# A change to a kernel

A Trainium2 kernel in Tile. Each change is traced through the code before it is run; then its result is given, and at the end why.

## The inputs

From the reference program:

~~~python
D_MODEL = 2048
BATCH = 1
SEQ = 256
DEPTH = 1
CHUNK = 64
HEAD_DIM = 128
MIX_WIDTH = D_MODEL
N_HEADS_FOX = MIX_WIDTH // (2 * HEAD_DIM)
N_HEADS_SB = MIX_WIDTH // (2 * HEAD_DIM)
WIDTH_FOX = N_HEADS_FOX * HEAD_DIM
WIDTH_SB = N_HEADS_SB * HEAD_DIM
IN_COLS = 3 * WIDTH_FOX + N_HEADS_FOX + 3 * WIDTH_SB
D_FF = ((8 * D_MODEL // 3 + 255) // 256) * 256
CONV_WIDTH = 3
Q_BLOCK = 128
EPS = 1e-6
kernel_name = "fox_stickbreak_hybrid_convffn"
_drawn_inputs = setup_inputs
def setup_inputs(seed: int = 0) -> dict:
    key = jax.random.key(seed)
    ks = jax.random.split(key, 14)
    nrm = jax.random.normal
    f32 = jnp.float32
    return {
        "x": nrm(ks[0], (BATCH, SEQ, D_MODEL), f32),
        "attn_norm": 1.0 + 0.02 * nrm(ks[1], (DEPTH, D_MODEL), f32),
        "w_in": nrm(ks[2], (DEPTH, D_MODEL, IN_COLS), f32) * D_MODEL ** -0.5,
        "b_forget": 3.0 + 0.5 * nrm(ks[3], (DEPTH, N_HEADS_FOX), f32),
        "q_norm": 1.0 + 0.02 * nrm(ks[4], (DEPTH, HEAD_DIM), f32),
        "k_norm": 1.0 + 0.02 * nrm(ks[5], (DEPTH, HEAD_DIM), f32),
        "out_norm_fox": 1.0 + 0.02 * nrm(ks[6], (DEPTH, WIDTH_FOX), f32),
        "out_norm_sb": 1.0 + 0.02 * nrm(ks[7], (DEPTH, WIDTH_SB), f32),
        "w_out": nrm(ks[8], (DEPTH, MIX_WIDTH, D_MODEL), f32) * MIX_WIDTH ** -0.5,
        "ffn_norm": 1.0 + 0.02 * nrm(ks[9], (DEPTH, D_MODEL), f32),
        "w_up": nrm(ks[10], (DEPTH, D_MODEL, 2 * D_FF), f32) * D_MODEL ** -0.5,
        "conv_w": nrm(ks[11], (DEPTH, CONV_WIDTH, 2 * D_FF), f32) * CONV_WIDTH ** -0.5,
        "conv_b": 0.02 * nrm(ks[12], (DEPTH, 2 * D_FF), f32),
        "w_down": nrm(ks[13], (DEPTH, D_FF, D_MODEL), f32) * D_FF ** -0.5,
    }
def setup_inputs(seed=0):
    import zlib
    import numpy as np
    out = dict(_drawn_inputs(seed))
    spreads = {}
    factors = {'q_norm': 6.291,
     'k_norm': 5.396,
     'out_norm_fox': 5.074,
     'out_norm_sb': 5.313,
     'ffn_norm': 4.844,
     'conv_b': 5.169}
    for name, (base, spread) in spreads.items():
        noise = np.random.default_rng([zlib.crc32(name.encode()), seed]).standard_normal(out[name].shape)
        drawn = base * np.exp(spread * noise) if base else spread * noise
        out[name] = __import__('jax').numpy.asarray(drawn.astype(out[name].dtype))
    for name, factor in factors.items():
        out[name] = (out[name] * factor).astype(out[name].dtype)
    return out
~~~

## The kernel

This version passes the check below.

~~~python
from collections import deque
from contextlib import ExitStack, nullcontext
import concourse.bass as bass
import concourse.tile as tile
from concourse import mybir
from concourse._compat import with_exitstack
F32 = mybir.dt.float32
F32R = mybir.dt.float32r
AF = mybir.ActivationFunctionType
ALU = mybir.AluOpType
AX = mybir.AxisListType
P = 128
D = 2048
S = 256
NT = S // P
KT = D // P
HD = 128
NH = 8
WF = NH * HD
IN_COLS = 6 * WF + NH
DFF = 5632
NFT = DFF // P
EPS = 1e-6
BIG = -1.0e30
QSCALE = HD ** -0.5
C_ID, C_TRI, C_ONE = (P * i for i in range(3))
C_ROW = 3 * P
R_A, R_B, R_C, R_01, R_2, R_3, R_H = 0, 1, 2, 3, 4, 5, 6
C_MF = C_ROW + R_H + NH
C_MS, C_NTRI, C_NONE = (C_MF + P * i for i in range(1, 4))
C_COLS = C_MF + 4 * P
AHEAD = 200
WINDOW = 2
FFN_PARTS = [(max(f, 0), f + 8) for f in range(-4, NFT - 4, 8)]
@with_exitstack
def hybrid_layer(
    ctx: ExitStack,
    tc: tile.TileContext,
    x: bass.AP,
    attn_norm: bass.AP,
    w_in: bass.AP,
    b_forget: bass.AP,
    q_norm: bass.AP,
    k_norm: bass.AP,
    out_norm_fox: bass.AP,
    out_norm_sb: bass.AP,
    w_out: bass.AP,
    ffn_norm: bass.AP,
    w_up: bass.AP,
    conv_w: bass.AP,
    conv_b: bass.AP,
    w_down: bass.AP,
    cst: bass.AP,
    out: bass.AP,
):
    nc = tc.nc
    act, dve = nc.scalar, nc.vector
    act.preload_act_table_set("natural_log_exp_and_others")
    xf = x.rearrange("b s d -> (b s) d")
    of = out.rearrange("b s d -> (b s) d")
    wi, wo, wu, wd = w_in[0], w_out[0], w_up[0], w_down[0]
    const = ctx.enter_context(tc.tile_pool(name="const", bufs=1))
    big = ctx.enter_context(tc.tile_pool(name="big", bufs=1))
    small = ctx.enter_context(tc.tile_pool(name="small", bufs=4))
    psa = ctx.enter_context(tc.tile_pool(name="psa", bufs=2, space=bass.MemoryType.PSUM))
    psb = ctx.enter_context(tc.tile_pool(name="psb", bufs=2, space=bass.MemoryType.PSUM))
    def f32(t):
        return t.bitcast(F32)
    NC2 = 2 * NFT
    cs = const.tile([P, C_MF], F32, name="cs")
    prow = const.tile([50, P], F32, name="prow")
    bf = const.tile([P, NH], F32, name="bf")
    x2 = big.tile([P, NT, D], F32, name="x2")
    xt = [x2[:, t, :] for t in range(NT)]
    xp = xf.rearrange("(t p) d -> p t d", p=P)
    def load_x(k, n):
        nc.sync.dma_start(x2[:, :, k * P : (k + n) * P], xp[:, :, k * P : (k + n) * P])
    with tc.high_priority(offset=AHEAD):
        load_x(0, 2)
        nc.sync.dma_start(cs[:, :P], cst[:, :P])
        nc.sync.dma_start(prow[:KT, :], attn_norm[0].rearrange("(n p) -> n p", p=P))
    ident = cs[:, C_ID : C_ID + P]
    tri = cs[:, C_TRI : C_TRI + P]
    tri_one = cs[:, C_TRI : C_TRI + 2 * P]
    ones = cs[:, C_ONE : C_ONE + P]
    def row(i):
        return cs[:, C_ROW + i : C_ROW + i + 1]
    def load_parameters(masks):
        r0 = KT
        for src, n in (
            (ffn_norm, KT), (out_norm_fox, NH), (out_norm_sb, NH), (q_norm, 1), (k_norm, 1)
        ):
            nc.sync.dma_start(prow[r0 : r0 + n, :], src[0].rearrange("(n p) -> n p", p=P))
            r0 += n
        nc.sync.dma_start(cs[:, P:], cst[:, P:C_MF])
        nc.sync.dma_start(masks, cst[:, C_MF:])
        nc.sync.dma_start(bf, b_forget.to_broadcast([P, NH]))
    def rsqrt(out_, ss, scale, n):
        a = small.tile([P, n], F32, name="rs_a", tag=f"rs_a{n}")
        y = small.tile([P, n], F32, name="rs_y", tag=f"rs_y{n}")
        u = small.tile([P, n], F32, name="rs_u", tag=f"rs_u{n}")
        dve.tensor_scalar(a, ss, scale, EPS, op0=ALU.mult, op1=ALU.add)
        act.activation(y, a, AF.Ln)
        act.activation(y, y, AF.Exp, scale=-0.5)
        dve.tensor_tensor(u, a, y, op=ALU.mult)
        dve.tensor_tensor(u, u, y, op=ALU.mult)
        dve.tensor_scalar(u, u, -0.5, 1.5, op0=ALU.mult, op1=ALU.add)
        dve.tensor_tensor(out_, y, u, op=ALU.mult)
    pcol = const.tile([P, 50], F32, name="pcol")
    ga = const.tile([P, KT], F32, name="ga")
    g_ffn = pcol[:, KT : 2 * KT]
    g_fox, g_sb = pcol[:, 2 * KT : 2 * KT + NH], pcol[:, 2 * KT + NH : 2 * KT + 2 * NH]
    g_q, g_k = pcol[:, 48:49], pcol[:, 49:50]
    def columns(dst, rows, n):
        pp = psb.tile([P, 512], F32, name="pp", tag="t")
        nc.tensor.transpose(pp[:, :n], rows, ident[:n, :n])
        dve.tensor_copy(dst, pp[:, :n])
    hT = big.tile([P, KT, 2, S], F32R, name="hT")
    def transposed_split(k, g):
        ps = psb.tile([P, 2, S], F32, name="ps_x", tag="t")
        for j in range(2):
            for t in range(NT):
                nc.tensor.transpose(
                    ps[:, j, t * P : (t + 1) * P], xt[t][:, (k + j) * P : (k + j + 1) * P], ident
                )
        for j in range(2):
            i = k + j
            act.activation(hT[:, i, 0, :], ps[:, j, :], AF.Identity, scale=g[:, i : i + 1])
            dve.scalar_tensor_tensor(
                hT[:, i, 1, :], ps[:, j, :], g[:, i : i + 1], f32(hT[:, i, 0, :]),
                op0=ALU.mult, op1=ALU.subtract,
            )
    def sums_of_squares(ss, c):
        for t in range(NT):
            junk = late.tile([P, 512], F32, name="junk", tag="raw", bufs=4)
            act.activation(junk, xt[t][:, c * 512 : (c + 1) * 512], AF.Square, accum_out=ss[:, t, c : c + 1])
    def token_factors(ss, n):
        rstd = const.tile([P, NT], F32, name=f"rstd{n}")
        ssum = small.tile([P, NT], F32, name="ssum", tag="ssum")
        dve.tensor_reduce(ssum, ss, axis=AX.X, op=ALU.add)
        rsqrt(rstd, ssum, 1.0 / D, NT)
        dg = []
        for t in range(NT):
            dg.append(small.tile([P, P], F32, name="dg", tag="dg", bufs=2))
            dve.tensor_scalar(dg[t], ident, rstd[:, t : t + 1], None, op0=ALU.mult)
        return rstd, dg
    def in_every_partition(dg, n, pool):
        R = pool.tile([P, S], F32, name=f"R{n}")
        pr = psb.tile([P, S], F32, name="pr", tag="t")
        for t in range(NT):
            nc.tensor.matmul(pr[:, t * P : (t + 1) * P], ones, dg[t], start=t == 0, stop=t == NT - 1)
        dve.tensor_copy(R, pr)
        return R
    waiting = deque()
    def step():
        for g in list(waiting)[:WINDOW]:
            if next(g, g) is g:
                waiting.remove(g)
    def finish():
        while waiting:
            step()
    def load(src, into=None):
        raw = into if into is not None else wraw.tile([P, 2048], F32, name="w_raw", tag="w_raw")
        a, b = src.shape[1:]
        nc.sync.dma_start(raw[:, : a * b].rearrange("p (a b) -> p a b", a=a), src)
        return raw
    def split(raw, a, b):
        hi = whi.tile([P, 2048], F32R, name="w_hi", tag="w_hi")
        lo = wlo.tile([P, 2048], F32R, name="w_lo", tag="w_lo")
        n = a * b
        act.copy(hi[:, :n], raw[:, :n])
        dve.tensor_tensor(lo[:, :n], raw[:, :n], f32(hi[:, :n]), op=ALU.subtract)
        return (
            hi[:, :n].rearrange("p (a b) -> p a b", a=a),
            lo[:, :n].rearrange("p (a b) -> p a b", a=a),
        )
    def weights(src, a, b):
        with tc.high_priority(offset=AHEAD):
            return split(load(src), a, b)
    def rows_of(w, k0, n, c0, cols):
        return w[k0 * P : (k0 + n) * P, c0 : c0 + cols].rearrange("(k p) c -> p k c", p=P)
    def in_three(accs, parts, n, lhs, starts, stops):
        hi, lo = parts
        order = [(i, l, hi) for i in range(n) for l in range(2)] + [(i, 0, lo) for i in range(n)]
        for j, (i, l, r) in enumerate(order):
            for t, o in enumerate(accs):
                nc.tensor.matmul(
                    o, lhs(i, l, t), r[:, i, :], start=starts and j == 0,
                    stop=stops and j == 3 * n - 1, skip_group_check=len(accs) == 1 and not starts,
                )
    def of_half(h, part, t):
        return h[:, part, t * P : (t + 1) * P]
    def token_major(lhs, w, k0, nk, c0, cols, pieces=None, before=None):
        acc = psa.tile([P, NT, 512], F32, name="acc", tag="acc")
        k = 0
        for n in pieces or [4] * (nk // 4):
            if before:
                before(k, n)
            parts = weights(rows_of(w, k0 + k, n, c0, cols), n, cols)
            in_three(
                [acc[:, t, :cols] for t in range(NT)], parts, n,
                lambda i, part, t: of_half(lhs(k + i), part, t), k == 0, k + n == nk,
            )
            k += n
            step()
        return acc
    def from_features(acc, parts, kh, n=8):
        hi, lo = parts
        for i0 in range(0, 8, n):
            for i in range(i0, i0 + n):
                k = 8 * kh + i
                for j in range(2):
                    nc.tensor.matmul(
                        acc[:, j, :], hi[:, i, j * P : (j + 1) * P],
                        hT[:, k].rearrange("p a b -> p (a b)"), start=k == 0, stop=False,
                    )
            for i in range(i0, i0 + n):
                k = 8 * kh + i
                for j in range(2):
                    nc.tensor.matmul(
                        acc[:, j, S:], lo[:, i, j * P : (j + 1) * P], hT[:, k, 0, :],
                        start=False, stop=k == KT - 1,
                    )
    def feature_major(w, c0, pool, tag):
        acc = pool.tile([P, 2, 512], F32, name="pu", tag=tag)
        for kh in range(2):
            from_features(acc, weights(rows_of(w, 8 * kh, 8, c0, 2 * P), 8, 2 * P), kh)
            step()
        return acc
    def summed(pool, acc, tag, **kw):
        t2 = pool.tile([P, 2, S], F32, name="t2", tag=tag, **kw)
        with tc.high_priority(offset=2 * AHEAD):
            act.copy(t2, acc[:, :, S:])
            dve.tensor_tensor(t2, acc[:, :, :S], t2, op=ALU.add)
        return t2
    with ExitStack() as actx:
        at = actx.enter_context(tc.tile_pool(name="at", bufs=1))
        pss = actx.enter_context(tc.tile_pool(name="pss", bufs=2, space=bass.MemoryType.PSUM))
        tmp = actx.enter_context(tc.tile_pool(name="tmp", bufs=2))
        wraw = actx.enter_context(tc.tile_pool(name="wraw", bufs=3))
        whi = actx.enter_context(tc.tile_pool(name="whi", bufs=2))
        wlo = actx.enter_context(tc.tile_pool(name="wlo", bufs=2))
        late = actx.enter_context(tc.tile_pool(name="late", bufs=1))
        def project(c0, cols, **kw):
            return token_major(lambda k: hT[:, k], wi, 0, KT, c0, cols, **kw)
        def scaled(dst, ps, t):
            act.activation(dst, ps, AF.Identity, scale=rstd1[:, t : t + 1])
        def to_heads(dst, rows, t, scale):
            ps = psb.tile([P, 4, P], F32, name="ps_h", tag="t")
            for h in range(4):
                nc.tensor.transpose(ps[:, h, :], rows[:, h * HD : (h + 1) * HD], ident)
            act.activation(dst[:, :, t * P : (t + 1) * P], ps, AF.Identity, scale=scale)
        def fox_rows(acc, dst, g):
            rows = []
            for t in range(NT):
                raw = late.tile([P, 512], F32, name="raw", tag="raw", bufs=4)
                scaled(raw, acc[:, t, :], t)
                rows.append(raw)
            for t in range(NT):
                raw = rows[t]
                r3 = raw.rearrange("p (h d) -> p h d", h=4)
                sq = late.tile([P, 512], F32, name="sq", tag="raw", bufs=4)
                dve.tensor_tensor(sq, raw, raw, op=ALU.mult)
                ss = small.tile([P, 4], F32, name="ss", tag="ss")
                dve.tensor_reduce(ss, sq.rearrange("p (h d) -> p h d", h=4), axis=AX.X, op=ALU.add)
                r = small.tile([P, 4], F32, name="r", tag="r")
                rsqrt(r, ss, 1.0 / HD, 4)
                dve.tensor_tensor(r3, r3, r.unsqueeze(2).to_broadcast([P, 4, HD]), op=ALU.mult)
            yield
            yield
            for t in range(NT):
                to_heads(dst, rows[t], t, g)
                yield
        oT = [late.tile([P, 2, S], F32R, name=f"oT{h}") for h in range(2 * NH - 4)]
        oT += [hT[:, KT - 4 + i] for i in range(4)]
        ssq = [late.tile([P, S], F32, name=f"ssq{i}") for i in range(2)]
        def attended(po, h, g, group):
            o = oT[group * NH + h]
            act.activation(o[:, 0, :], po, AF.Identity, scale=g[:, h : h + 1])
            dve.scalar_tensor_tensor(
                o[:, 1, :], po, g[:, h : h + 1], f32(o[:, 0, :]), op0=ALU.mult, op1=ALU.subtract
            )
            if h == 0:
                act.activation(ssq[group], po, AF.Square)
            else:
                sq = tmp.tile([P, S], F32, name="osq", tag="t1", bufs=3)
                act.activation(sq, po, AF.Square)
                dve.tensor_tensor(ssq[group], ssq[group], sq, op=ALU.add)
        def opening(k, n):
            if k % 4 and k > 2:
                return
            n = 2 if k < 4 else 4
            with tc.high_priority(offset=AHEAD):
                if k == 0:
                    columns(ga, prow[:KT, :], KT)
                else:
                    load_x(k, n)
                for j in range(k, k + n, 2):
                    transposed_split(j, ga)
        acc_q0 = project(0, 512, pieces=(2,) * 8, before=opening)
        masks = late.tile([P, 4 * P], F32, name="masks", tag="raw", bufs=4)
        load_parameters(masks)
        ss1 = const.tile([P, NT, 4], F32, name="ss1")
        for c in range(4):
            sums_of_squares(ss1, c)
        rstd1, dg1 = token_factors(ss1, 1)
        columns(pcol, prow, 50)
        identR = at.tile([P, P], F32R, name="identR")
        masksR = at.tile([P, 4 * P], F32R, name="masksR")
        dve.tensor_copy(identR, ident)
        dve.tensor_copy(masksR, masks)
        maskS, ntri = masksR[:, P : 2 * P], masksR[:, 2 * P :]
        mask2 = f32(masksR[:, :P]).unsqueeze(1).to_broadcast([P, 2, P])
        gq = const.tile([P, 1], F32, name="gq")
        dve.tensor_scalar(gq, g_q, QSCALE, None, op0=ALU.mult)
        def heads_tile(name):
            return at.tile([P, 4, S], F32, name=name, tag="qk", bufs=4)
        qT0 = heads_tile("qA0")
        waiting.append(fox_rows(acc_q0, qT0, gq))
        step()
        vA = at.tile([P, NT, WF], F32, name="vA")
        lf = at.tile([P, 2, NT, NH], F32, name="lf")[:, 0]
        for j in range(3):
            acc = project(2 * WF + 344 * j, 344)
            n = 344 if j < 2 else 336
            for t in range(NT):
                scaled(vA[:, t, 344 * j : 344 * j + n], acc[:, t, :n], t)
                if j == 2:
                    dve.scalar_tensor_tensor(
                        lf[:, t, :], acc[:, t, 336:344], rstd1[:, t : t + 1], bf,
                        op0=ALU.mult, op1=ALU.add,
                    )
        chi = at.tile([P, S], F32R, name="chi")
        cL = at.tile([P, S], F32R, name="cL")
        cR = at.tile([P, S], F32, name="cR")
        def gates():
            la = tmp.tile([P, NT, NH], F32, name="la", tag="la")
            act.activation(la, lf, AF.Abs)
            act.activation(la, la, AF.Exp, scale=-1.0)
            act.activation(la, la, AF.Ln, bias=1.0)
            dve.scalar_tensor_tensor(lf, lf, 0.0, la, op0=ALU.min, op1=ALU.subtract)
            lrep = tmp.tile([P, NT, 16, NH], F32, name="lrep", tag="t1", bufs=3)
            for t in range(NT):
                dve.tensor_copy(lrep[:, t], lf[:, t, :].unsqueeze(1).to_broadcast([P, 16, NH]))
            yield
            pc = psb.tile([P, 512], F32, name="pc", tag="t")
            l0 = lrep[:, 0].rearrange("p a b -> p (a b)")
            l1 = lrep[:, 1].rearrange("p a b -> p (a b)")
            nc.tensor.matmul(pc[:, :S], l0, tri_one, start=True, stop=False)
            nc.tensor.matmul(pc[:, P:S], l1, tri, start=False, stop=True)
            clo = tmp.tile([P, S], F32, name="clo", tag="t1", bufs=3)
            act.copy(chi, pc[:, :S])
            dve.tensor_tensor(clo, pc[:, :S], f32(chi), op=ALU.subtract)
            ct = tmp.tile([P, S], F32, name="ct", tag="t1", bufs=3)
            dve.tensor_scalar(ct, clo, row(R_B), row(R_C), op0=ALU.mult, op1=ALU.add)
            dve.scalar_tensor_tensor(cL, f32(chi), row(R_A), ct, op0=ALU.mult, op1=ALU.add)
            ct2 = tmp.tile([P, S], F32, name="ct2", tag="t1", bufs=3)
            dve.tensor_scalar(ct2, clo, row(R_3), row(R_01), op0=ALU.mult, op1=ALU.add)
            dve.scalar_tensor_tensor(cR, f32(chi), row(R_2), ct2, op0=ALU.mult, op1=ALU.add)
        waiting.append(gates())
        step()
        def fox_head(h, qT, kT, first):
            while any(g in waiting for g in first):
                yield
            cRh = tmp.tile([P, S], F32R, name="cRh", tag="cRh")
            dve.tensor_scalar(cRh, cR, row(R_H + h), None, op0=ALU.mult)
            yield
            ps = pss.tile([P, 3, P], F32, name="ps_s", tag="s")
            q, k = qT[:, h % 4, :], kT[:, h % 4, :]
            s0, s1 = ps[:, 0, :], ps[:, 1:3, :].rearrange("p a b -> p (a b)")
            nc.tensor.matmul(s0, q[:, :P], k[:, :P], start=True, stop=False)
            nc.tensor.matmul(s1, q[:, P:], k, start=False, stop=False)
            nc.tensor.matmul(s0, cL[:, :P], cRh[:, :P], start=False, stop=False)
            nc.tensor.matmul(s1, cL[:, P:], cRh, start=False, stop=True)
            diagonal = ps[:, 0::2, :]
            dve.tensor_tensor(diagonal, diagonal, mask2, op=ALU.add)
            nm = small.tile([P, NT], F32, name="nm", tag="nm")
            dve.tensor_reduce(nm[:, 0:1], s0, axis=AX.X, op=ALU.max, negate=True)
            dve.tensor_reduce(nm[:, 1:2], s1, axis=AX.X, op=ALU.max, negate=True)
            l = small.tile([P, NT], F32, name="l", tag="l")
            pr = tmp.tile([P, 3, P], F32, name="pr", tag="pr")
            p0, p1 = pr[:, 0, :], pr[:, 1:3, :].rearrange("p a b -> p (a b)")
            act.activation(p0, s0, AF.Exp, bias=nm[:, 0:1], accum_out=l[:, 0:1])
            act.activation(p1, s1, AF.Exp, bias=nm[:, 1:2], accum_out=l[:, 1:2])
            rl = small.tile([P, NT], F32, name="rl", tag="rl")
            dve.reciprocal(rl, l)
            dve.tensor_scalar(p0, p0, rl[:, 0:1], None, op0=ALU.mult)
            dve.tensor_scalar(p1, p1, rl[:, 1:2], None, op0=ALU.mult)
            yield
            yield
            pt = pss.tile([P, 3, P], F32, name="ps_p", tag="s")
            for i in range(3):
                nc.tensor.transpose(pt[:, i, :], pr[:, i, :], ident)
            pT = tmp.tile([P, 3, P], F32, name="pT", tag="pT")
            act.copy(pT, pt)
            yield
            po = psb.tile([P, S], F32, name="ps_o", tag="t")
            hs = slice(h * HD, (h + 1) * HD)
            nc.tensor.matmul(po, vA[:, 0, hs], pT[:, 0:2, :].rearrange("p a b -> p (a b)"), start=True, stop=False)
            nc.tensor.matmul(po[:, P:], vA[:, 1, hs], pT[:, 2, :], start=False, stop=True)
            attended(po, h, g_fox, 0)
        for half in range(2):
            if half:
                qT = heads_tile("qA1")
                waiting.append(fox_rows(project(512, 512), qT, gq))
                step()
            else:
                qT = qT0
            kT = heads_tile(f"kA{half}")
            waiting.append(fox_rows(project(WF + 512 * half, 512), kT, g_k))
            step()
            first = list(waiting)
            for h in range(4 * half, 4 * half + 4):
                waiting.append(fox_head(h, qT, kT, first))
        B0 = 3 * WF + NH
        R1 = in_every_partition(dg1, 1, at)
        R1q = at.tile([P, S], F32, name="R1q")
        dve.tensor_scalar(R1q, R1, QSCALE, None, op0=ALU.mult)
        def sb_heads(c0, scale, name):
            dst = heads_tile(name)
            for i in range(0, 4, 2):
                acc = feature_major(wi, c0 + i * P, psa, "acc")
                t2 = summed(tmp, acc, "t2", bufs=1)
                dve.tensor_tensor(
                    dst[:, i : i + 2, :], t2, scale.unsqueeze(1).to_broadcast([P, 2, S]), op=ALU.mult
                )
            return dst
        def sb_head(h, qT, kT, v):
            q, k = qT[:, h % 4, :], kT[:, h % 4, :]
            ps = pss.tile([P, 3, P], F32, name="ps_z", tag="s")
            z0, z1 = ps[:, 0:2, :].rearrange("p a b -> p (a b)"), ps[:, 2, :]
            zz = ps.rearrange("p a b -> p (a b)")
            mm = nc.tensor.matmul
            mm(z0, k[:, :P], q, start=True, stop=False)
            mm(z1, k[:, P:], q[:, P:], start=False, stop=False)
            mm(ps[:, 0, :], identR, maskS, start=False, stop=False)
            mm(z1, identR, maskS, start=False, stop=True)
            e = tmp.tile([P, 3 * P], F32, name="e", tag="pr")
            act.activation(e, zz, AF.Abs)
            act.activation(e, e, AF.Exp, scale=-1.0)
            act.activation(e, e, AF.Ln, bias=1.0)
            sp = tmp.tile([P, 3 * P], F32, name="sp", tag="sp", bufs=1)
            dve.scalar_tensor_tensor(sp, zz, 0.0, e, op0=ALU.max, op1=ALU.add)
            sps = tmp.tile([P, 2, 3 * P], F32R, name="sps", tag="sps")
            act.copy(sps[:, 0, :], sp)
            dve.tensor_tensor(sps[:, 1, :], sp, f32(sps[:, 0, :]), op=ALU.subtract)
            yield
            for i in range(2):
                s = sps[:, i, :]
                mm(z0, ntri[:, :P], s[:, : 2 * P], start=False, stop=False, skip_group_check=True)
                mm(ps[:, 1, :], ntri[:, P:], s[:, 2 * P :], start=False, stop=False, skip_group_check=True)
                mm(z1, ntri[:, :P], s[:, 2 * P :], start=False, stop=i == 1, skip_group_check=True)
            w = tmp.tile([P, 3, P], F32, name="w", tag="pT")
            act.activation(w, ps, AF.Exp)
            yield
            po = psb.tile([P, S], F32, name="ps_o", tag="t")
            hs = slice((h % 4) * HD, (h % 4 + 1) * HD)
            mm(po, v[:, 0, hs], w[:, 0:2, :].rearrange("p a b -> p (a b)"), start=True, stop=False)
            mm(po[:, P:], v[:, 1, hs], w[:, 2, :], start=False, stop=True)
            attended(po, h, g_sb, 1)
        for half in range(2):
            qT = sb_heads(B0 + 512 * half, R1q, f"qB{half}")
            kT = sb_heads(B0 + WF + 512 * half, R1, f"kB{half}")
            v = at.tile([P, NT, 512], F32, name=f"vB{half}", tag="vB", bufs=1)
            acc = project(B0 + 2 * WF + 512 * half, 512)
            for t in range(NT):
                scaled(v[:, t, :], acc[:, t, :], t)
            for h in range(4 * half, 4 * half + 4):
                waiting.append(sb_head(h, qT, kT, v))
        ss2 = const.tile([P, NT, 4], F32, name="ss2")
        def next_rows(c):
            for k in range(4 * c, 4 * c + 4, 2):
                transposed_split(k, g_ffn)
            yield
        for group in range(2):
            rg = const.tile([P, NT], F32, name=f"rg{group}")
            if group == 1:
                finish()
            for c in range(4):
                acc = token_major(lambda k: oT[group * NH + k], wo, group * NH, NH, 512 * c, 512)
                if c == 0:
                    pg = psb.tile([P, NT], F32, name="pg", tag="t")
                    for t in range(NT):
                        nc.tensor.matmul(
                            pg[:, t : t + 1], ssq[group][:, t * P : (t + 1) * P], ones[:, 0:1],
                            start=t == 0, stop=t == NT - 1,
                        )
                    rsqrt(rg, pg, 1.0 / WF, NT)
                for t in range(NT):
                    xs = xt[t][:, c * 512 : (c + 1) * 512]
                    dve.scalar_tensor_tensor(
                        xs, acc[:, t, :], rg[:, t : t + 1], xs, op0=ALU.mult, op1=ALU.add
                    )
                if group == 1:
                    sums_of_squares(ss2, c)
                    waiting.append(next_rows(c))
    rstd2, dg2 = token_factors(ss2, 2)
    ccol = const.tile([P, 4, NC2], F32, name="ccol")
    wlo = ctx.enter_context(tc.tile_pool(name="wlo2", bufs=3))
    whi = ctx.enter_context(tc.tile_pool(name="whi2", bufs=3))
    wraw = ctx.enter_context(tc.tile_pool(name="wraw2", bufs=4))
    wsum = ctx.enter_context(tc.tile_pool(name="wsum", bufs=1))
    ff = ctx.enter_context(tc.tile_pool(name="ff", bufs=2))
    fu = ctx.enter_context(tc.tile_pool(name="fu", bufs=1))
    psf = ctx.enter_context(tc.tile_pool(name="psf", bufs=2, space=bass.MemoryType.PSUM))
    crow = ff.tile([NC2, 4, P], F32, name="crow", tag="val", bufs=1)
    nc.sync.dma_start(crow[:, :3, :], conv_w[0].rearrange("w (n p) -> n w p", p=P))
    nc.sync.dma_start(crow[:, 3, :], conv_b[0].rearrange("(n p) -> n p", p=P))
    up = [fu.tile([P, 2, 2 + S], F32, name=f"up{i}") for i in range(2)]
    for u in up:
        dve.memset(u[:, :, 0:2], 0.0)
    tokens = []
    def parameters():
        tokens.append(in_every_partition(dg2, 2, const))
        pc = psb.tile([P, 4, NC2], F32, name="pcc", tag="t")
        for i in range(4):
            nc.tensor.transpose(pc[:, i, :], crow[:, i, :], ident[:NC2, :NC2])
        dve.tensor_copy(ccol, pc)
    steps = []
    def new_step(load, sums, prepare, matmuls, follow=None):
        steps.append((load, sums, prepare, matmuls, follow))
    class Part:
        def __init__(self, f_lo, f_hi):
            self.f_lo, self.f_hi = f_lo, f_hi
            self.pairs, self.gates, self.sums = [], [], []
            self.done = 0
    def convolved(ps, f0, tag, bufs):
        u = up[f0 // 2 % 2 ^ (f0 >= NFT)]
        yield
        t2 = ff.tile([P, 2, S], F32, name="t2", tag="t2")
        act.copy(t2, ps[:, :, S:])
        dve.tensor_tensor(t2, ps[:, :, :S], t2, op=ALU.add)
        R = tokens[0].unsqueeze(1).to_broadcast([P, 2, S])
        dve.tensor_tensor(u[:, :, 2:], t2, R, op=ALU.mult)
        yield
        yield
        a = ff.tile([P, 2, S], F32, name=tag, tag=tag, bufs=bufs)
        taps = [ff.tile([P, 2, S], F32, name="tap", tag="t2") for _ in range(2)]
        for j in range(2):
            f = f0 + j
            act.activation(
                a[:, j, :], u[:, j, 2:], AF.Identity,
                scale=ccol[:, 2, f : f + 1], bias=ccol[:, 3, f : f + 1],
            )
        for w in range(2):
            for j in range(2):
                f = f0 + j
                act.activation(
                    taps[w][:, j, :], u[:, j, w : w + S], AF.Copy, scale=ccol[:, w, f : f + 1]
                )
        yield
        for tap in taps:
            dve.tensor_tensor(a, a, tap, op=ALU.add)
        return a
    def gate_follows(part, ps, f0):
        a = yield from convolved(ps, f0, "gate", 4)
        yield
        act.activation(a, a, AF.Silu)
        part.gates.append(a)
    T5, S2, S4, T7 = (0, 1), (1, 1), (1, 0), (0, 0)
    def val_follows(part, ps, f0):
        a = yield from convolved(ps, NFT + f0, "val", 1)
        gate = part.gates[(f0 - part.f_lo) // 2]
        dve.tensor_tensor(gate, gate, a, op=ALU.mult)
        yield
        g2 = ff.tile([P, 2, 2, S], F32R, name="g2", tag="g2", bufs=7)
        act.copy(g2[:, 0], gate)
        yield
        dve.tensor_tensor(g2[:, 1], gate, f32(g2[:, 0]), op=ALU.subtract)
        part.pairs.append(g2)
        half = len(part.gates) // 2
        if f0 == part.f_hi - 2:
            both = [(part.gates[n], part.gates[n + half]) for n in range(half)]
            for g1, g2 in both:
                a11, a21 = g1[:, :, :P], g1[:, :, P:]
                a12, a22 = g2[:, :, :P], g2[:, :, P:]
                dve.tensor_tensor(a11, a11, a21, op=ALU.subtract)
                dve.tensor_tensor(a21, a21, a22, op=ALU.subtract)
                dve.scalar_tensor_tensor(a22, a11, -1.0, a22, op0=ALU.mult, op1=ALU.subtract)
                dve.tensor_tensor(a12, a12, a22, op=ALU.add)
            yield
            for gs in both:
                s = ff.tile([P, 2, 2, 2, S], F32R, name="s", tag="s")
                for i, g in enumerate(gs):
                    act.copy(s[:, 0, i], g)
                part.sums.append(s)
            yield
            for s, gs in zip(part.sums, both):
                for i, g in enumerate(gs):
                    dve.tensor_tensor(s[:, 1, i], g, f32(s[:, 0, i]), op=ALU.subtract)
    def up_pieces(part, f0, follows):
        c0 = f0 * P + (DFF if follows is val_follows else 0)
        cell = []
        def piece(kh):
            mem = {}
            def loads():
                mem["raw"] = load(rows_of(wu, 8 * kh, 8, c0, 2 * P))
            def prepare():
                mem["parts"] = split(mem["raw"], 8, 2 * P)
            def matmuls():
                if kh == 0:
                    cell.append(psa.tile([P, 2, 512], F32, name="pu", tag="acc"))
                from_features(cell[0], mem["parts"], kh, 8 if c0 else 4)
            new_step(loads, None, prepare, matmuls, (lambda: follows(part, cell[0], f0)) if kh else None)
        piece(0)
        yield
        piece(1)
        yield
    def added(c, ps, t, op=ALU.add, final=False):
        xs = xt[t][:, c : c + 512]
        dve.tensor_tensor(xs, xs, ps, op=op)
        if final:
            nc.sync.dma_start(of[t * P : (t + 1) * P, c : c + 512], xs)
        yield
    def down_in_seven(part, c0, final=False):
        nk = (part.f_hi - part.f_lo) // 2
        w11, w12, w21, w22 = (
            rows_of(wd, part.f_lo + nk * h, nk, c0 + i * 512, 512) for h in range(2) for i in range(2)
        )
        mem = {}
        def of_pairs(h, t):
            return lambda i, p, _: part.pairs[(nk * h + i) // 2][:, p, i % 2, t * P : (t + 1) * P]
        def of_sums(q):
            n, t = q
            return lambda i, p, _: part.sums[i // 2][:, p, n, i % 2, t * P : (t + 1) * P]
        def plus(into, src):
            nc.gpsimd.dma_start(
                mem[into][:, : nk * 512].rearrange("p (a b) -> p a b", a=nk), src, accum_op=ALU.add
            )
        def product(bank, new, lhs, weights, to, op=ALU.add, load_=None, sums=None, then=None):
            t, h = to
            def loads():
                for name, src in load_ or ():
                    mem[name] = load(src)
            def prepare():
                mem["parts", bank, to] = split(mem[weights], nk, 512)
                if then:
                    then()
            def matmuls():
                if new:
                    pool, tag = (psf, "a") if bank == "bank_a" else (psb, "t")
                    mem[bank] = pool.tile([P, 512], F32, name=bank, tag=tag)
                in_three([mem[bank]], mem["parts", bank, to], nk, lhs(), new, True)
            done = mem["done", to] = mem.get(("done", to), to == (1, 0)) + 1
            new_step(
                loads, sums, prepare, matmuls,
                lambda: added(c0 + 512 * h, mem[bank], t, op, final and done == 2),
            )
        def sum_of(a, b, into, then=None):
            def sums():
                if into not in mem:
                    mem[into] = wsum.tile([P, 2048], F32, name="w_sum", tag="w_sum")
                w, x, y = (mem[m][:, : nk * 512] for m in (into, a, b))
                dve.tensor_tensor(w, x, y, op=ALU.add)
                if then:
                    then()
            return sums
        product("bank_a", True, lambda: of_pairs(0, 0), "11", (0, 0), load_=[("11", w11)])
        yield
        product("bank_c", True, lambda: of_pairs(1, 0), "21", (0, 0), load_=[("21", w21)])
        yield
        product("bank_b", True, lambda: of_sums(T5), "w", (1, 1), load_=[("12", w12)], sums=sum_of("11", "12", "w", lambda: plus("12", w22)))
        yield
        product("bank_a", False, lambda: of_sums(S2), "w", (0, 1), ALU.subtract, [("22", w22)], sum_of("w", "22", "w"), lambda: plus("w", w21))
        yield
        product("bank_a", False, lambda: of_sums(T7), "12", (1, 1), ALU.subtract)
        yield
        product("bank_b", False, lambda: of_sums(S4), "22", (0, 1))
        yield
        product("bank_a", False, lambda: of_pairs(1, 1), "w", (1, 0))
        yield
    def down_plain(part, c, final=False):
        n = (part.f_hi - part.f_lo) // 4
        cell = []
        def piece(kh):
            mem = {}
            def loads():
                mem["raw"] = load(rows_of(wd, part.f_lo + 4 * kh, 4, c, 512))
            def prepare():
                mem["parts"] = split(mem["raw"], 4, 512)
            def matmuls():
                if kh == 0 and final:
                    acc = psa.tile([P, NT, 512], F32, name="acc", tag="acc")
                    cell.extend(acc[:, t, :] for t in range(NT))
                elif kh == 0:
                    cell.extend(psf.tile([P, 512], F32, name="bank_a", tag="a") for _ in range(NT))
                in_three(
                    cell, mem["parts"], 4,
                    lambda i, p, t: of_half(part.pairs[2 * kh + i // 2][:, :, i % 2], p, t),
                    kh == 0, kh == n - 1,
                )
            def follow():
                for t in range(NT):
                    yield from added(c, cell[t], t, final=final)
            new_step(loads, None, prepare, matmuls, follow if kh == n - 1 else None)
        for kh in range(n):
            piece(kh)
            yield
    last = None
    for f_lo, f_hi in FFN_PARTS:
        part = Part(f_lo, f_hi)
        pieces = [
            p for f in range(f_lo, f_hi, 2) for follows in (gate_follows, val_follows)
            for p in [up_pieces(part, f, follows)] * 2
        ]
        behind = deque(g for c in (0, 1024) for g in [down_in_seven(last, c)] * 7 if last)
        for i, piece in enumerate(pieces):
            next(piece)
            if i >= 16 - 14 and behind:
                next(behind.popleft())
        last = part
    for c in (0, 1024):
        halves = [down_plain(last, c + i * 512, final=True) for i in range(2)]
        for g in halves + halves:
            next(g)
    ctx.enter_context(
        tc.manual_schedule(
            engines={mybir.EngineType.PE, mybir.EngineType.DVE, mybir.EngineType.Activation, mybir.EngineType.SP}
        )
    )
    LOAD, SUM, SPLIT = 6, 4, 2
    following = []
    def follow():
        following[:] = [g for g in following if next(g, g) is not g]
    for n in range(-LOAD, len(steps) + 8):
        def at(ahead, what):
            if 0 <= n + ahead < len(steps) and steps[n + ahead][what]:
                return steps[n + ahead][what]()
        with tc.high_priority(offset=2 * AHEAD) if n < 0 else nullcontext():
            at(LOAD, 0)
            follow()
            at(SPLIT, 2)
            follow()
            at(SUM, 1)
            at(0, 3)
            if n >= 0:
                step()
            if n == 1:
                parameters()
            follows = at(0, 4)
            if follows:
                following.append(follows)
def _constants():
    import numpy as np
    c = np.zeros((P, C_COLS), np.float32)
    i, j = np.arange(P)[:, None], np.arange(P)[None, :]
    c[:, C_ID : C_ID + P] = i == j
    c[:, C_TRI : C_TRI + P] = i <= j
    c[:, C_ONE : C_ONE + P] = 1.0
    c[:, C_NTRI : C_NTRI + P] = np.where(i >= j, -1.0, 0.0)
    c[:, C_NONE : C_NONE + P] = -1.0
    c[:, C_MF : C_MF + P] = np.where(j > i, BIG, 0.0)
    c[:, C_MS : C_MS + P] = np.where(i >= j, BIG, 0.0)
    p = np.arange(P)
    r = c[:, C_ROW:C_MF]
    r[:, R_A] = p < 8
    r[:, R_B] = (p >= 8) & (p < 16)
    r[:, R_C] = (p >= 16) & (p < 32)
    r[:, R_01] = p < 16
    r[:, R_2] = np.where((p >= 16) & (p < 24), -1.0, 0.0)
    r[:, R_3] = np.where((p >= 24) & (p < 32), -1.0, 0.0)
    for h in range(NH):
        r[:, R_H + h] = (p % NH == h) & (p < 32)
    return c
_INS = [
    "x", "attn_norm", "w_in", "b_forget", "q_norm", "k_norm", "out_norm_fox", "out_norm_sb",
    "w_out", "ffn_norm", "w_up", "conv_w", "conv_b", "w_down",
]
_OUTS = [((1, S, D), "float32")]
def kernel(**inputs):
    import numpy as _np
    import concourse.bacc as _bacc
    import concourse.tile as _tile
    from concourse import mybir as _mybir
    from concourse.bass_utils import run_bass_kernel_spmd as _run
    nc = _bacc.Bacc("TRN2", target_bir_lowering=False, num_devices=1)
    given = {name: _np.ascontiguousarray(inputs[name]) for name in _INS}
    given["cst"] = _constants()
    arrays, args = {}, []
    for name, a in given.items():
        arrays[f"in_{name}_dram"] = a
        args.append(nc.dram_tensor(f"in_{name}_dram", a.shape, _mybir.dt.from_np(a.dtype), kind="ExternalInput").ap())
    for i, (shape, dtype) in enumerate(_OUTS):
        dt = _mybir.dt.from_np(_np.dtype(dtype))
        args.append(nc.dram_tensor(f"out_{i}_dram", shape, dt, kind="ExternalOutput").ap())
    with _tile.TileContext(nc) as tc:
        hybrid_layer(tc, *args)
    r = _run(nc, [arrays], core_ids=[0])
    got = tuple(r.results[0][f"out_{i}_dram"] for i in range(len(_OUTS)))
    return got[0]
~~~

## The check

Each version is built for the chip and then run in the instruction-level simulator with its race detector on. The run must end, and the outputs must be finite and agree with the reference within bounds. A version can fail by a data race, a semaphore race, a deadlock, NaN or inf, wrong values, a read of memory that it has not written, or a refusal by the build. The simulator fills memory that was never written with NaN and refuses most reads of bytes that still belong to an earlier tile. Tile gives a tile its slot at its first write; tiles of one tag take their slots in the order in which the code first writes them, while other ready work may be reordered; a deadlock over slots is found when the kernel is built. The race detector takes semaphore waits and drains, with what follows from them, as order. Queue order serves between TensorE's matmuls and transposes, except in the row-tile case below; on another engine it does not order a compute instruction's write after an earlier compute instruction's read, whatever the distance. It also counts as data races, when nothing orders them, two engines on one PSUM bank and 32-partition quadrant, reads included; two matmuls from different row tiles of one tiling mode into one bank and quadrant; and two Pool instructions in which different Q7 cores both read or both write the same 16 partitions, the cores being counted from each operand's start partition. A wait on an engine's compute instruction covers its earlier compute instructions. Most reads of SBUF or PSUM bytes last written under another tensor's name are refused, padding included.

## Change 1, to the kernel above

~~~diff
--- before.py
+++ after.py
@@ -31,7 +31,7 @@
 C_COLS = C_MF + 4 * P
 AHEAD = 200
 WINDOW = 2
-FFN_PARTS = [(max(f, 0), f + 8) for f in range(-4, NFT - 4, 8)]
+FFN_PARTS = [(f, min(f + 8, NFT)) for f in range(0, NFT, 8)]
 @with_exitstack
 def hybrid_layer(
     ctx: ExitStack,
@@ -696,23 +696,22 @@
         for kh in range(n):
             piece(kh)
             yield
-    last = None
+    behind = deque()
     for f_lo, f_hi in FFN_PARTS:
         part = Part(f_lo, f_hi)
         pieces = [
             p for f in range(f_lo, f_hi, 2) for follows in (gate_follows, val_follows)
             for p in [up_pieces(part, f, follows)] * 2
         ]
-        behind = deque(g for c in (0, 1024) for g in [down_in_seven(last, c)] * 7 if last)
         for i, piece in enumerate(pieces):
             next(piece)
-            if i >= 16 - 14 and behind:
-                next(behind.popleft())
-        last = part
-    for c in (0, 1024):
-        halves = [down_plain(last, c + i * 512, final=True) for i in range(2)]
-        for g in halves + halves:
-            next(g)
+            for _ in range((0, 0, 1, 1, 1, 1, 1, 2)[i] if len(pieces) < 16 else int(i > 1)):
+                if behind:
+                    next(behind.popleft())
+        if f_hi < NFT:
+            behind.extend(g for c in (0, 1024) for g in [down_in_seven(part, c)] * 7)
+    for of_last in [None, None, 0, None, None, 1,None, None,2, None, 3]:
+        next(down_plain(part, 512 * of_last, final=True) if of_last is not None else behind.popleft())
     ctx.enter_context(
         tc.manual_schedule(
             engines={mybir.EngineType.PE, mybir.EngineType.DVE, mybir.EngineType.Activation, mybir.EngineType.SP}
~~~

### Trace

1. The diff, in order.
- `FFN_PARTS` becomes `(f, min(f + 8, NFT)) for f in range(0, NFT, 8)`. It touches the tags "gate", "g2", "s" and "w_sum", and the row ranges of `w_down`.
- `last = None` becomes `behind = deque()`, kept across parts.
- The per-part `behind` and the test `i >= 16 - 14` go. Pops now follow `(0, 0, 1, 1, 1, 1, 1, 2)[i]` for a short part and `int(i > 1)` otherwise.
- `behind.extend(...)` queues fourteen products of each part with `f_hi < NFT`.
- The tail mixes popped products with `down_plain(part, 512 * of_last, final=True)`. It touches psa tag "acc", `xt` and `of`.

2. Part ranges. NFT = 5632/128 = 44. The old parts were (0,4), (4,12), ..., (36,44). The new ones are (0,8), (8,16), (16,24), (24,32), (32,40), (40,44). They cover 0 to 43 once, so no row of `w_down` is lost or doubled. `nk` = 4 for each of the first five parts, so `nk * 512` = 2048 fits `w_raw` and `w_sum` exactly. Indices close.

3. Counts and order of steps. An eight-feature part has 4 × 2 × 2 = 16 pieces. With `int(i > 1)`, 14 products are popped, which is what the preceding part queued; for part (0,8) the deque is empty and nothing is popped. The last part has f = 40 and 42, hence 8 pieces p0 to p7, and pops 0+0+1+1+1+1+1+2 = 7. The tail list holds seven `None`, which take the other seven. Name the products b0 to b13, with b7 to b13 for c0 = 1024, and the plain ones d0 to d3. From p7, at step N, the order is: p7 N, b5 N+1, b6 N+2, b7 N+3, b8 N+4, d0 N+5, b9 N+6, b10 N+7, d1 N+8, b11 N+9, b12 N+10, d2 N+11, b13 N+12, d3 N+13. No pop meets an empty deque.

4. `down_plain` on four features. `n = (44 - 40) // 4` = 1, so the single `piece(0)` has start and stop both true and attaches `follow`, since `kh == n - 1`. Dropping the generator after one `next` leaves `cell` and `mem` alive in the closures of `steps`. The lhs reads `part.pairs[0]` and `[1]`. Is pair 1 there by d0? It is appended by the seventh resumption of the val follower, as step 5 counts, at iteration N+4; d0's matmuls are at N+5. It is there.

5. When the last part writes its sums. `f0 == part.f_hi - 2` holds at f0 = 42, whose val pieces are p6 and p7. The follower is appended at the end of iteration N, and `follow()` runs twice an iteration, each time before `at(0, 3)`. Resumptions of `val_follows`:
- 1 stops at the first yield of `convolved`;
- 2 writes t2 and u;
- 3 is idle;
- 4 writes a and the taps;
- 5 adds the taps and multiplies the gate;
- 6 copies `g2[:, 0]`;
- 7 subtracts, appends the pair and changes the gates in place;
- 8 runs `act.copy(s[:, 0, i], g)`.

Two resumptions an iteration from N+1 put the eighth at N+4. With two gates, `half` = 1, so one "s" tile is written although no `down_in_seven` of this part reads it.

6. Is a slot of "s" free at N+4? The tile is `ff.tile([P, 2, 2, 2, S], F32R, name="s", tag="s")` in a pool of `bufs=2`. Part (32,40) has four gates, so `half` = 2, and its two "s" tiles hold both slots. The eleventh "s" tile therefore needs the slot of the ninth or of the tenth, which are `part.sums[0]` and `part.sums[1]` of (32,40). Its readers on TensorE are the `of_sums` products: b2 to b5 for c0 = 0, and b9 (T5), b10 (S2), b11 (T7), b12 (S4) for c0 = 1024. The last four are matmuls at N+6, N+7, N+9 and N+10, all traced after the write at N+4. The slot cannot be released before b12.

7. Can the engines get round that? `manual_schedule` lists PE, DVE, Activation and SP, so the program order stands on each. Activation stops at the "s" copy of N+4. The matmuls of b9 need `split`, whose `act.copy(hi[:, :n], raw[:, :n])` is traced at iteration N+6 - 2 = N+4, in the second block, `at(SPLIT, 2)`. Resumption 8 is the second `follow()` of N+4, after that prepare, so b9's split is ahead of it. b10's split comes at N+5, behind the blocked copy, as do b11's at N+7 and b12's at N+8. So b10 waits on an Activation copy that sits behind the "s" copy, and the "s" copy waits on b10 to b12. The cycle is closed and involves no timing.

8. The same question for the eight-feature parts. There piece 15 is followed by b13 only, and b12, the last `of_sums`, precedes piece 15. Resumption 8 comes four iterations after piece 15, so every reader is already traced. Those parts are free of the cycle; only the last part, with products left over for the tail, has it.

9. Other tags. "g2" has seven slots: four pairs of (32,40), live until b13, and two of the last part make six. "gate" has four slots: at the last part the two new tiles replace gates whose sums have already been made from them. "acc" has two slots of two banks; the d steps are spaced by products, which use psf and psb. Nothing further is blocked.

10. Output order. `final` on d2 sends `of` columns 1024 to 1535 for both t through `added`, in the two resumptions of N+12. Does any product still owe these columns? b13 has `to` = (1, 0), that is t = 1 and c0 + 512·0 = 1024, and its follower runs at N+13. It adds into `xt[1][:, 1024:1536]` after the store has been issued, so the store would lack that product. Part (32,40) gives block (1, 0) nothing else, so rows 128 to 255 there would be wrong by a whole part. This is a second fault, and it shows only if the kernel runs.

11. Weighing. The slot cycle of steps 6 and 7 follows from program order alone, is certain on every schedule and is met while the kernel is built. The early store of step 10 would give wrong values, but only in a run. The forecast is a deadlock over the slots of tag "s".

Verdict before the run: it deadlocks (chance of passing: 3 in 100).

### Result

The version deadlocked.

~~~text
DeadlockException: Deadlock detected!
Tile s_8954 (needed by I-8955, InstTensorCopy from kernel.py::585) is waiting for a slot of tag 's' (without tag= or offset=, a tile's tag is its name) of pool 'ff' (bufs=2); all of that tag's slots are held by s_8484, s_8487.
If the tiles on a line above must be live at the same time, raise bufs= for their tag or give some of them another tag.
  line 785, in kernel: with _tile.TileContext(nc) as tc:
~~~

## Trying a fix

Steps 5 to 7 found it: s_8954 is the last part's unread sum tile; s_8484 and s_8487 are part (32,40)'s. Skip that block. The tail list also needs b13 before d2 (step 10) and two steps between b9 and b10, whose sum otherwise overwrites `w` before b9's split.

~~~diff
--- before.py
+++ after.py
@@ -570,5 +570,5 @@
         part.pairs.append(g2)
         half = len(part.gates) // 2
-        if f0 == part.f_hi - 2:
+        if f0 == part.f_hi - 2 and part.f_hi < NFT:
             both = [(part.gates[n], part.gates[n + half]) for n in range(half)]
             for g1, g2 in both:
@@ -711,5 +711,5 @@
         if f_hi < NFT:
             behind.extend(g for c in (0, 1024) for g in [down_in_seven(part, c)] * 7)
-    for of_last in [None, None, 0, None, None, 1,None, None,2, None, 3]:
+    for of_last in [None, None, 0, None, 1, None, None, None, None, 2, 3]:
         next(down_plain(part, 512 * of_last, final=True) if of_last is not None else behind.popleft())
     ctx.enter_context(
~~~

No eleventh "s" tile is written. The tail becomes b7, b8, d0, b9, d1, b10 to b13, d2, d3. In iteration N+4 b9's split of `w` now precedes b10's sum, and d2's stores follow every addition. Still seven pops; at most four "w_raw" tiles are live, and "acc" slots are read out before reuse. Closely spaced products reuse `bank_a` only after `added` is traced. A missed dependence there is the remaining risk; passing is expected. Chance of passing: 90 in 100.

The patched version passed the check.

The run confirms the three mends together, not one by one; the version was not run on a chip. It cures the cycle, adds no wait beyond order that the data needs, and gives up only the unread sums and the old tail spacing, with d2 and d3 now last. "two steps between b9 and b10" means two steps apart: b9 is at N+6 and b10 at N+8, with d1 alone between. "at most four "w_raw" tiles are live" holds of the slots, not of the printed order: at N+1 the load for d1 asks for a fifth tile while those of b7, b8, d0 and b9 still have readers to come, and it waits for reads traced by N+2, none of which needs a later load. No other place needs mending.

## Why change 1 failed

A tile whose tag has all slots held waits for the last access, here the last reader, of one of the holders. If the last readers of all of them need work queued behind the waiting tile's first write on an engine kept in program order, nothing can move. The message gives the two held slots; the printed order gives the rest. Before the change, all fourteen products were popped by the last up piece, so each `of_sums` reader came before the unread write.

Two faults lay behind it, found in the code and shown by no run. A column block may be stored only after its last addition. Also, `w` is one buffer: `at(SUM, 1)` runs four steps ahead and `at(SPLIT, 2)` two, so a sum that rewrites `w` must belong to a product at least two steps after the one that splits its old value. With b9 at N+6 and b10 at N+7, the sum came at N+3 and the split at N+4. The former loop put an up piece between these two products and all plain products after the others.

On a chip. The build stops while the instructions are being ordered, so no program exists and nothing reaches a chip.

The trace in hindsight. Steps 5 to 7 decided it and hold; the message confirms the tag, the pool, `bufs=2` and a copy as the waiter, but does not name the readers. One detail is false: step 9 keeps all four pairs of (32, 40) live until b13, but `of_pairs(0, 0)` in b7 is the last reader of pairs 0 and 1, and only pairs 2 and 3 last until b13; its bound of six of seven slots stands. Step 10 holds in the code but was never run by itself; the patched version puts b13 at N+11 and d2 at N+12. The trace missed the order on `w`: step 3 gives b9 N+6 and b10 N+7, and no step compares the sum of one with the split of the other. Had only the cycle been mended, the code would have split wrong weights for b9. Step 7 took `manual_schedule` to keep program order on Activation, which the deadlock bears out.

To carry over. When a change moves queued readers past the end of their producing loop, check that the final iteration's write to the same tag, even one nobody reads, does not precede, on an engine kept in program order, work needed by the readers that must free its slot. Then check the spacing of the moved steps against every buffer that they rewrite in place.
